# A change to a kernel

A Trainium2 kernel in raw Bass. Each change is traced through the code before it is run; then its result is given, and at the end why.

## The inputs

From the reference program:

~~~python
D_MODEL = 2048
BATCH = 1
SEQ = 256
DEPTH = 1
N_MIXERS = 2
EPS = 1e-6
ML_HEADS = 8
ML_DQK = 128
ML_DV = 256
ML_CHUNK = 64
GATE_CAP = 15.0
SW_HEADS = 32
SW_KV_HEADS = 4
SW_HEAD_DIM = 64
SW_WINDOW = 128
SW_BLOCK = 128
D_FF = 5632
CONV_WIDTH = 3
kernel_name = "hybrid_mlstm_swa_convffn_adaln"
_drawn_inputs = setup_inputs
def setup_inputs(seed: int = 0) -> dict:
    key = jax.random.key(seed)
    ks = jax.random.split(key, 24)
    D, F = D_MODEL, D_FF
    H = ML_HEADS
    ml_in = 2 * H * ML_DQK + 2 * H * ML_DV + 2 * H
    sw_in = (SW_HEADS + 2 * SW_KV_HEADS) * SW_HEAD_DIM
    def nrm(k, shape, scale):
        return jax.random.normal(k, shape, jnp.float32) * scale
    f_bias = jnp.linspace(3.0, 6.0, H, dtype=jnp.float32)
    gate_bias = jnp.concatenate([nrm(ks[4], (H,), 0.1), f_bias + nrm(ks[5], (H,), 0.1)])
    return {
        "x": nrm(ks[0], (BATCH, SEQ, D), 1.0),
        "c": nrm(ks[1], (BATCH, D), 1.0),
        "l0_w_mod": nrm(ks[2], (D, 6 * D), 0.5 * D ** -0.5),
        "l0_b_mod": nrm(ks[3], (6 * D,), 0.01),
        "l0_w_in": nrm(ks[6], (D, ml_in), D ** -0.5),
        "l0_gate_bias": gate_bias,
        "l0_h_norm": 1.0 + nrm(ks[7], (H * ML_DV,), 0.02),
        "l0_w_out": nrm(ks[8], (H * ML_DV, D), (H * ML_DV) ** -0.5),
        "l0_w_up": nrm(ks[9], (D, 2 * F), D ** -0.5),
        "l0_conv_w": nrm(ks[10], (CONV_WIDTH, 2 * F), CONV_WIDTH ** -0.5),
        "l0_conv_b": nrm(ks[11], (2 * F,), 0.01),
        "l0_w_down": nrm(ks[12], (F, D), F ** -0.5),
        "l1_w_mod": nrm(ks[13], (D, 6 * D), 0.5 * D ** -0.5),
        "l1_b_mod": nrm(ks[14], (6 * D,), 0.01),
        "l1_w_qkv": nrm(ks[15], (D, sw_in), D ** -0.5),
        "l1_q_norm": 1.0 + nrm(ks[16], (SW_HEAD_DIM,), 0.02),
        "l1_k_norm": 1.0 + nrm(ks[17], (SW_HEAD_DIM,), 0.02),
        "l1_sinks": nrm(ks[18], (SW_HEADS,), 1.0),
        "l1_w_out": nrm(ks[19], (SW_HEADS * SW_HEAD_DIM, D), (SW_HEADS * SW_HEAD_DIM) ** -0.5),
        "l1_w_up": nrm(ks[20], (D, 2 * F), D ** -0.5),
        "l1_conv_w": nrm(ks[21], (CONV_WIDTH, 2 * F), CONV_WIDTH ** -0.5),
        "l1_conv_b": nrm(ks[22], (2 * F,), 0.01),
        "l1_w_down": nrm(ks[23], (F, D), F ** -0.5),
    }
def setup_inputs(seed=0):
    import zlib
    import numpy as np
    out = dict(_drawn_inputs(seed))
    spreads = {}
    factors = {'l0_b_mod': 4.938, 'l0_h_norm': 78.974, 'l0_conv_b': 87.613}
    for name, (base, spread) in spreads.items():
        noise = np.random.default_rng([zlib.crc32(name.encode()), seed]).standard_normal(out[name].shape)
        drawn = base * np.exp(spread * noise) if base else spread * noise
        out[name] = __import__('jax').numpy.asarray(drawn.astype(out[name].dtype))
    for name, factor in factors.items():
        out[name] = (out[name] * factor).astype(out[name].dtype)
    return out
~~~

## The kernel

This version passes the check below. Parts that the changes do not touch are left out, as marked.

~~~python
import concourse.bass as bass
from concourse import mybir
from contextlib import ExitStack
def hybrid_mlstm_convffn_adaln_kernel(nc, x_d, c_d, w_mod, b_mod, w_in, gate_bias, h_norm, w_out,
                                      w_up, conv_w, conv_b, w_down, out_d):
    f32 = mybir.dt.float32
    f32r = mybir.dt.float32r
    ALU = mybir.AluOpType
    ACT = mybir.ActivationFunctionType
    ds = bass.ds
    P = 128
    SEQ, D = x_d.shape[1], x_d.shape[2]
    TB = SEQ // P
    KT = D // P
    H = gate_bias.shape[0] // 2
    DV = h_norm.shape[0] // H
    DK = (w_in.shape[1] - 2 * H * DV - 2 * H) // (2 * H)
    F = w_down.shape[0]
    FT = F // P
    COL_K, COL_V, COL_O, COL_G = H * DK, 2 * H * DK, 2 * H * DK + H * DV, 2 * H * DK + 2 * H * DV
    EPS, GATE_CAP = 1e-6, 15.0
# ... lines 22 to 26 left out
    PAIRS = (K_FIRST // 2, (KT - K_FIRST) // 2)
# ... lines 28 to 66 left out
    with ExitStack() as ctx:
        def sem(name):
            return ctx.enter_context(nc.semaphore(name))
        KB = 1024
# ... lines 71 to 79 left out
        acc = place("acc", [P, 2, D], 80 * KB)
# ... lines 81 to 86 left out
        xnT = hm_full[:, :, 1, :]
# ... lines 88 to 135 left out
        scale_p = place("scale_p", [P, KT], tail + 7680)
        shift_p = place("shift_p", [P, KT], tail + 7744)
# ... lines 138 to 141 left out
        ps = ctx.enter_context(nc.psum_tensor("ps", [P, 8, 512], f32))
# ... lines 143 to 165 left out
        colsum_done = sem("colsum_done")
# ... lines 167 to 169 left out
        sc_made = sem("sc_made")
# ... lines 171 to 177 left out
        y_last, z_made, diag_made, rstd_row, t_made = (sem("y_last"), sem("z_made"), sem("diag_made"),
# ... lines 179 to 250 left out
        def _(sp):
# ... lines 252 to 339 left out
            def load_down_chunk(n, first):
                for q in range(first, 4):
# ... lines 342 to 370 left out
        def _(pool):
# ... lines 372 to 384 left out
            def clear_acc(n):
                nc.gpsimd.memset(acc[:, n % 2, :], 0.0).then_inc(acc_cleared, 1)
                pool.wait_ge(acc_cleared, n + 1)
                col = MOD_ORDER[n]
                pool.dma_start(acc[0:1, n % 2, :], b_mod[col:col + D].rearrange("(a n) -> a n", a=1))\
                    .then_inc(acc_ready[n % 2], 16)
            pool.wait_ge(sq_made, TB)
            nc.gpsimd.tensor_scalar(ms, ss, 1.0 / D, EPS, ALU.mult, ALU.add).then_inc(ms_made, 1)
            pool.wait_ge(ms_made, 1)
            nc.gpsimd.tensor_tensor(rstd, ms, minus_half, ALU.pow).then_inc(rstd_made, 1)
            pool.wait_ge(colsum_done, 4)
            clear_acc(2)
            pool.wait_ge(colsum_done, 6)
            clear_acc(3)
# ... lines 399 to 409 left out
                pool.wait_ge(exp_made, 2 * h + 2)
                own = weights[:].rearrange("p (b t) -> p b t", b=3)[:, 0:3:2, :]
                nc.gpsimd.affine_select(out=own, in_=own, compare_op=ALU.is_ge, fill=0.0, base=0,
                                        pattern=[[0, 2], [1, P]], channel_multiplier=-1)\
                         .then_inc(masked, 1)
            def head(h):
                pool.wait_ge(h_ms_made, 2 * h + 2)
                wait_from_1(pool, gated_made, 2 * h)
                nc.gpsimd.tensor_tensor(h_scale, h_ms, minus_half, ALU.pow).then_inc(h_scale_made, 1)
                pool.wait_ge(tanh_made, h + 1)
                nc.gpsimd.tensor_scalar(o_sig[:], o_sig[:], 0.5, 0.5, ALU.mult, ALU.add)\
                         .then_inc(sig_made, 1)
                if h + 1 < H:
                    mask(h + 1)
            nc.gpsimd.memset(v[:, :, :, DV], 1.0).then_inc(v_ones, 1)
            pool.wait_ge(m_made, 1)
            pool.dma_start(m_rows_d[:, :], m_row[:]).then_inc(m_out, 16)
            pool.wait_ge(m_out, 16)
            for h in range(H):
                pool.dma_start(m_bc[h][:], m_rows_d[h, :].partition_broadcast(P)).then_inc(m_bc_in[h], 16)
            mask(0)
            for h in range(5):
                head(h)
            pool.wait_ge(g_summed, 4)
            clear_acc(4)
            for h in range(5, H):
                head(h)
            def add_y(i):
                for t in range(TB):
                    pool.wait_ge(y_scaled, 4 + 2 * i + t + 1)
                    part = x[:, t, ds(i * QUARTER, QUARTER)]
                    nc.gpsimd.tensor_tensor(part, part, y_tmp[:, t, :], ALU.add).then_inc(x_added, 1)
            for t in range(TB):
                pool.wait_ge(x_in[t], 32)
# ... lines 444 to 453 stand in the diff
                        pair = F_TILE[n] + k
                        part = ds((2 * i + k) * SEQ, SEQ)
                        pool.wait_ge(silu_made, 2 * i + pair + 1)
                        pool.wait_ge(conv_done, 4 * i + 2 * pair + 2)
                        nc.gpsimd.tensor_tensor(act_full[:, k, :], conv_gate[:, k, :],
                                                conv_val[:, k, :], ALU.mult).then_inc(prod_made, 1)
                        pool.wait_ge(prod_made, 2 * i + pair + 1)
                        pool.wait_ge(act_hi_made, 2 * i + pair + 1)
                        nc.gpsimd.tensor_tensor(act_lo[:, part], act_full[:, k, :],
                                                act_hi[:, part].bitcast(f32), ALU.subtract)\
                                 .then_inc(pair_done, 1)
        @block.scalar
        def _(act):
            def split_hi(v, plus=0):
                if v >= 2 * N_UNITS:
                    return
                if v < V_OUT:
                    act.wait_ge(half_in[v % 8], 16 * (v // 8 + 1))
                elif v % 2 == 0:
                    act.wait_ge(raw_in[v // 2 % 4], 16 * ((v - V_OUT) // 8 + 1) + 2 * plus)
                nc.scalar.activation(w_hi[:, v % 4, :],
                                     raw[:, v // 2 % 4, (v % 2) * HALF:(v % 2 + 1) * HALF],
                                     ACT.Copy).then_inc(w_hi_made, 1)
            def slot_hi(p):
                wait_from_1(act, half_done, p)
                split_hi(p + 3)
            def first_half(u, plus=0):
                act.wait_ge(half_done, 2 * u + 1 + plus)
                split_hi(2 * u + 4, plus)
            def second_half(u, plus=0):
                act.wait_ge(half_done, 2 * u + 2 + plus)
            def sums_of_squares():
                for t in range(TB):
                    nc.scalar.activation(xn0[:, t, :], x[:, t, :], ACT.Square,
                                         accum_out=ss[:, t:t + 1]).then_inc(sq_made, 1)
            def normalise(n):
                act.wait_ge(rstd_made, n + 1)
                for t in range(TB):
                    nc.scalar.activation(xn0[:, t, :], x[:, t, :], ACT.Copy,
                                         scale=rstd[:, t:t + 1]).then_inc(xn_made, 1)
            def copy_xT0():
                for g in range(KT // 2):
                    act.wait_ge(xT_ready, g + 1)
                    nc.scalar.activation(xnT[:, 2 * g:2 * g + 2, :],
                                         ps[:, 4 + g % 4, :].rearrange("p (k t) -> p k t", k=2),
                                         ACT.Copy).then_inc(xT_copied, 1)
            def modulate_hi(n, first, last):
                for k in range(first, last):
                    nc.scalar.activation(hm_hi[:, k, :], xnT[:, k, :], ACT.Identity,
                                         bias=shift_p[:, k:k + 1], scale=scale_p[:, k:k + 1])\
# ... lines 504 to 515 left out
            nc.scalar.activation(cT[:], ps[:, 0, 0:KT], ACT.Copy).then_inc(params_made, 1)
            for n in range(2):
                col = MOD_ORDER[n]
                act.wait_ge(acc_cleared, n + 1)
                act.dma_start(acc[0:1, n, :], b_mod[col:col + D].rearrange("(a n) -> a n", a=1))\
# ... lines 521 to 526 left out
            nc.scalar.activation(hnT[:], ps[:, 1, 0:KT], ACT.Copy).then_inc(params_made, 1)
            act.wait_ge(params_T, 3)
            nc.scalar.activation(cvT[:], ps[:, 2, 0:4 * 2 * FT], ACT.Copy).then_inc(params_made, 1)
            copy_xT0()
            def scale_shift(n, count, src, out, plus_one):
                act.wait_ge(colsum_done, count)
                if plus_one:
                    nc.scalar.activation(out, src, ACT.Copy, bias=1.0).then_inc(sc_made, 1)
                else:
                    nc.scalar.activation(out, src, ACT.Copy).then_inc(sc_made, 1)
            def store_strip(m):
                for b in range(2):
                    nc.scalar.activation(strip_sums(0, m)[b], bank_heads(0, m, b), ACT.Copy)\
                             .then_inc(evac0, 1)
            def seed_strip(m):
# ... lines 542 to 547 left out
                for b in range(2):
                    nc.scalar.activation(bank_heads(1, m, b), strip_sums(1, m)[b], ACT.Copy)\
                             .then_inc(seeded, 1)
            def take_strip(m):
                for b in range(2):
                    nc.scalar.activation(strip_sums(1, m)[b], bank_heads(1, m, b), ACT.Copy)\
# ... lines 554 to 556 left out
            def copy_kqT(s):
# ... lines 558 to 560 left out
                for b in range(2):
                    nc.scalar.activation(kq[:, f + 2 * b:f + 2 * b + 2, :],
                                         ps[:, b, :].rearrange("p (f t) -> p f t", f=2), ACT.Copy)\
# ... lines 564 to 566 left out
            scale_shift(0, 1, ps[:, SUM_BANK[0], 0:K_FIRST], scale_p[:, 0:K_FIRST], True)
            scale_shift(1, 2, ps[:, SUM_BANK[1], 0:K_FIRST], shift_p[:, 0:K_FIRST], False)
            act.wait_ge(sc_made, 2)
# ... lines 570 to 575 left out
            for p in range(V_PASS1):
# ... lines 577 to 581 left out
                if p == V_PASS1 - 2:
                    scale_shift(0, 4, ps[:, SUM_BANK[0], K_FIRST:KT], scale_p[:, K_FIRST:KT], True)
                    scale_shift(1, 6, ps[:, SUM_BANK[1], K_FIRST:KT], shift_p[:, K_FIRST:KT], False)
                    act.wait_ge(sc_made, 4)
# ... lines 586 to 600 left out
            def copy_g_bc(b, count, bank):
                act.wait_ge(g_summed, count)
                nc.scalar.activation(g_bc[:, b * QUARTER:(b + 1) * QUARTER], ps[:, bank, :],
                                     ACT.Copy).then_inc(g_copied, 1)
            def attend(e):
                if e == 0:
                    act.wait_ge(g_ready, 1)
                    nc.scalar.activation(f_row[:], ps[F_ROW0:F_ROW0 + H, 2, 0:SEQ], ACT.Copy)\
                             .then_inc(f_copied, 1)
                    act.wait_ge(gb_scaled, 1)
                    nc.scalar.activation(th_i[:], ps[0:H, 2, 0:SEQ], ACT.Tanh, bias=gate_b15[:, 0:1],
                                         scale=1.0 / GATE_CAP).then_inc(th_made, 1)
                    act.wait_ge(f_copied, 1)
                    nc.scalar.activation(f_row[:], f_row[:], ACT.Tanh, bias=gate_b15[:, 1:2],
                                         scale=1.0 / GATE_CAP).then_inc(th_made, 1)
                    nc.scalar.preload_act_table_set("natural_log_exp_and_others")
                if e == 1:
                    act.wait_ge(th_made, 2)
                    nc.scalar.activation(f_row[:], f_row[:], ACT.Exp, scale=-GATE_CAP)\
# ... lines 620 to 627 left out
                if e == 4:
                    nc.scalar.preload_act_table_set("exp_and_others")
                    act.wait_ge(aem_ready, 1)
                    nc.scalar.activation(a_em[:, 0:2, :].rearrange("p a h -> p (a h)"), ps[:, 0, 0:2 * H],
                                         ACT.Copy).then_inc(aem_made, 1)
                    nc.scalar.activation(a_em[:, 2:4, :].rearrange("p a h -> p (a h)"),
                                         ps[:, 0, 2 * H:4 * H], ACT.Square, scale=EPS ** 0.5)\
                             .then_inc(aem_made, 1)
                h = head_at(e, E_PV + 2)
                if h is not None:
                    act.wait_ge(evac1, 2 * (4 + 2 * (h // 2) + 2))
                    wait_from_1(act, gated_made, 2 * h)
                    nc.scalar.activation(o_sig[:], o_acc[:, h, :, :], ACT.Tanh, scale=0.5)\
                             .then_inc(tanh_made, 1)
                h = head_at(e, E_SCORES + 1)
                if h is not None:
# ... lines 644 to 647 left out
                    nc.scalar.activation(weights[:, 0:SEQ], m_bc[h][:], ACT.Exp,
                                         bias=a_em[:, 0, h:h + 1], scale=-1.0).then_inc(exp_made, 1)
                    nc.scalar.activation(weights[:, SEQ:SEQ + P], m_bc[h][:, P:SEQ], ACT.Exp,
                                         bias=a_em[:, 1, h:h + 1], scale=-1.0).then_inc(exp_made, 1)
                h = head_at(e, E_PV + 1)
                if h is not None:
                    act.wait_ge(pv_done, h + 1)
                    wait_from_1(act, h_ms_made, 2 * h)
                    nc.scalar.activation(den_sq, ps[:, 2:4, DV], ACT.Square, scale=EPS ** 0.5)\
                             .then_inc(den_sq_made, 1)
                    for t in range(TB):
                        nc.scalar.activation(h_junk[:, t, :], ps[:, 2 + t, 0:DV], ACT.Square,
                                             scale=float(DV) ** -0.5, accum_out=h_ss[:, t:t + 1])\
                                 .then_inc(h_ss_made, 1)
                h = head_at(e, E_HT + 1)
                if h is not None:
                    act.wait_ge(hT_ready, h + 1)
                    for j in range(2):
                        nc.scalar.activation(o_hi[:, (2 * h + j) * SEQ:(2 * h + j + 1) * SEQ],
                                             ps[:, 0, j * SEQ:(j + 1) * SEQ], ACT.Copy,
                                             scale=hnT[:, 2 * h + j:2 * h + j + 1])\
                                 .then_inc(o_hi_made, 1)
                b, rest = divmod(e - E_GATE - 1, E_HEAD)
                if rest == 0 and 0 <= b < 4:
                    act.wait_ge(exp_made, (4, 8, 10, 12)[b])
                    copy_g_bc(b, b + 1, 1)
            for p in range(V_VO, V_OUT):
                slot_hi(p)
                if (p - V_VO) % PAIRS[1] == 0:
                    take_strip(STRIPS + 4 + (p - V_VO) // PAIRS[1] - 1)
                if p - V_PASS1 in KQ_COPY:
                    copy_kqT(KQ_COPY.index(p - V_PASS1))
                attend(p - V_VO)
            def squares(q, t):
                act.wait_ge(x_added, 2 + 2 * q + t + 1)
                if q:
                    act.wait_ge(sq_made, TB + 2 * (q - 1) + t + 1)
                nc.scalar.activation(sq_junk[:, t * QUARTER:(t + 1) * QUARTER],
                                     x[:, t, q * QUARTER:(q + 1) * QUARTER], ACT.Square,
                                     scale=float(D) ** -0.5, accum_out=ss_quarter[:, t, q:q + 1])\
                         .then_inc(sq_made, 1)
            def take_z(q):
                act.wait_ge(xT_ready, KT // 2 + q + 1)
                if q == 2:
                    act.wait_ge(mod_done, 2 + 3 * KT)
                for j in range(4):
# ... lines 694 to 715 stand in the diff
                if f in (20, 23, 29):
                    take_z((20, 23, 29).index(f))
# ... lines 718 to 723 stand in the diff
            def take_y(n, q):
                if n:
                    act.wait_ge(y_seeded, 2 * (4 * (n - 1) + q) + 2)
                for t in range(TB):
                    nc.scalar.activation(y_acc[:, t, q * QUARTER:(q + 1) * QUARTER],
                                         ps[:, 2 * (q % 2) + t, :], ACT.Copy).then_inc(y_taken, 1)
            def seed_y(n, q):
                act.wait_ge(y_taken, 2 * (4 * (n - 1) + q) + 2)
                if n == 2 and q >= 2:
                    act.wait_ge(y_scaled, 4 + 8 + 2 * (q - 2) + 2)
                else:
                    act.wait_ge(y_taken, 2 * (4 * n + q - 2) + 2)
                for t in range(TB):
                    nc.scalar.activation(ps[:, 2 * (q % 2) + t, :],
                                         y_acc[:, t, q * QUARTER:(q + 1) * QUARTER], ACT.Copy)\
                             .then_inc(y_seeded, 1)
            for n, tiles in enumerate(CHUNKS):
                with act.Fori(0, tiles // 2) as i:
                    for r in range(4):
                        u, pair = U_UP[n] + r, F_TILE[n] + r // 2
                        w = 2 * F_TILE[n] + r
                        dst = (conv_val if r % 2 else conv_gate)[:, r // 2, :]
                        col = 2 * i + (FT if r % 2 else 0) + pair
                        first_half(u, 8 * i)
                        if r % 2:
                            act.wait_ge(conv_done, 4 * i + w)
                            nc.scalar.activation(conv_gate[:, r // 2, :], conv_gate[:, r // 2, :],
                                                 ACT.Silu).then_inc(silu_made, 1)
                        second_half(u, 8 * i)
                        if w >= 2:
                            act.wait_ge(conv_done, 4 * i + w - 1)
                        nc.scalar.activation(up_sum[:, r % 2, :], ps[:, 4 + r, SEQ:2 * SEQ], ACT.Copy)\
                                 .then_inc(low_taken, 1)
                        split_hi(2 * u + 5, 8 * i)
                        act.wait_ge(up_made, 4 * i + w + 1)
                        act.wait_ge(pair_done, 2 * i + pair + 1)
                        nc.scalar.activation(dst, up_sum[:, r % 2, :], ACT.Identity,
                                             bias=cvT[:, ds(col + 3 * 2 * FT, 1)],
                                             scale=cvT[:, ds(col + 2 * 2 * FT, 1)])\
# ... lines 763 to 785 left out
        def _(dve):
# ... lines 787 to 794 left out
            def add_mod(m, tile, plus=0):
# ... lines 796 to 800 left out
                part = acc[:, chunk % 2, :]
                nc.vector.scalar_tensor_tensor(out=part, in0=src,
                                               scalar=cT[:, ds(tile, 1)], in1=part,
                                               op0=ALU.mult, op1=ALU.add).then_inc(mod_done, 1)
# ... lines 805 to 808 left out
            def add_m0(i):
# ... lines 810 to 813 left out
                part = acc[:, n, 0:M0_COLS]
                for j in m0_adds(i):
                    wait_from_1(dve, m0_used, m0_added(i - 1)[0] + m0_adds(i).index(j))
                    nc.vector.scalar_tensor_tensor(out=part, in0=m0[:, i % 8, j * M0_COLS:(j + 1) * M0_COLS],
                                                   scalar=cT[:, rt + j:rt + j + 1], in1=part,
                                                   op0=ALU.mult, op1=ALU.add).then_inc(m0_used, 1)
            def add_m1(i):
# ... lines 821 to 823 left out
                part = acc[:, n, M0_COLS:D]
                nc.vector.scalar_tensor_tensor(out=part, in0=m1[:, i % 3, :],
                                               scalar=cT[:, i % KT:i % KT + 1], in1=part,
                                               op0=ALU.mult, op1=ALU.add).then_inc(m1_used, 1)
            def modulate_lo(n, first, last):
                for k in range(first, last):
                    dve.wait_ge(hm_hi_made, n * KT + k + 1)
                    nc.vector.tensor_scalar(xnT[:, k, :], xnT[:, k, :], scale_p[:, k:k + 1],
                                            shift_p[:, k:k + 1], ALU.mult, ALU.add)\
                             .then_inc(hm_scaled, 1)
                    dve.wait_ge(hm_scaled, n * KT + k + 1)
                    nc.vector.tensor_tensor(hm_lo[:, k, :], xnT[:, k, :],
                                            hm_hi[:, k, :].bitcast(f32), ALU.subtract)\
                             .then_inc(hm_made, 1)
            for n in range(2):
                nc.vector.memset(acc[:, n, :], 0.0).then_inc(acc_cleared, 1)
            dve.wait_ge(gb_in, 32)
            nc.vector.tensor_scalar(gate_b15, gate_b, 1.0 / GATE_CAP, None, ALU.mult)\
# ... lines 842 to 847 left out
            dve.wait_ge(sc_made, 2)
# ... lines 849 to 854 left out
            for p in range(V_PASS1):
# ... lines 856 to 858 left out
                if p >= V_PASS1 - 2:
                    if p == V_PASS1 - 2:
                        dve.wait_ge(sc_made, 4)
# ... lines 862 to 869 left out
            def attend(e):
                if e == 1:
                    dve.wait_ge(lf_made, 1)
                    dve.wait_ge(consts_made, 4)
                    nc.vector.tensor_tensor_scan(neg_b[:], ones_row[:], neg_lf[:], 0.0, ALU.mult,
                                                 ALU.add).then_inc(b_made, 1)
                    dve.wait_ge(b_made, 1)
                    nc.vector.scalar_tensor_tensor(out=a_row[:], in0=th_i[:], scalar=GATE_CAP,
                                                   in1=neg_b[:], op0=ALU.mult, op1=ALU.add)\
# ... lines 879 to 886 left out
                if h is not None:
# ... lines 888 to 890 left out
                    nc.vector.scalar_tensor_tensor(out=probs[:], in0=ps[:, 1, 0:SEQ + P],
                                                   scalar=float(DK) ** -0.5, in1=weights[:],
                                                   op0=ALU.mult, op1=ALU.mult).then_inc(probs_made, 1)
# ... lines 894 to 904 left out
                if h is not None:
# ... lines 906 to 908 left out
                    for t in range(TB):
                        nc.vector.scalar_tensor_tensor(out=gated[:, t, :], in0=ps[:, 2 + t, 0:DV],
                                                       scalar=h_scale[:, t:t + 1], in1=o_sig[:, t, :],
                                                       op0=ALU.mult, op1=ALU.mult)\
                                 .then_inc(gated_made, 1)
                h = head_at(e, E_HT + 1)
                if h is not None:
                    dve.wait_ge(o_hi_made, 2 * h + 2)
                    for j in range(2):
                        k = 2 * h + j
                        nc.vector.scalar_tensor_tensor(out=o_lo[:, k * SEQ:(k + 1) * SEQ],
# ... lines 920 to 922 left out
                                                       op0=ALU.mult, op1=ALU.subtract)\
# ... lines 924 to 928 left out
            def scale_y(yq, unit_end):
                bank = 4 + 2 * (yq % 2)
                dve.wait_ge(half_done, 2 * unit_end + 2)
                dve.wait_ge(g_copied, 4)
                for t in range(TB):
                    dve.wait_ge(x_added, 2 * yq + t + 1)
                    nc.vector.tensor_tensor(y_tmp[:, t, :], ps[:, bank + t, :],
                                            g_bc[:, yq * QUARTER:(yq + 1) * QUARTER], ALU.mult)\
                             .then_inc(y_scaled, 1)
            def finish(q):
                part = slice(q * QUARTER, (q + 1) * QUARTER)
                dve.wait_ge(g_copied, 8)
                for t in range(TB):
# ... lines 942 to 945 left out
                    elif q == 3:
                        dve.wait_ge(half_done, 2 * N_UNITS)
                    dve.wait_ge(x_added, 2 * (4 + q) + t + 1)
                    nc.vector.tensor_tensor(y_tmp[:, t, :], ps[:, 2 * (q % 2) + t, :], g_bc[:, part],
                                            ALU.mult).then_inc(y_scaled, 1)
                    dve.wait_ge(y_scaled, 4 + 2 * (4 + q) + t + 1)
                    nc.vector.tensor_tensor(x[:, t, part], x[:, t, part], y_tmp[:, t, :], ALU.add)\
                             .then_inc(x_added, 1)
            for f in range(31):
                split_lo(V_OUT + f + 3)
                attend(V_OUT + f - V_VO)
                if f in (14, 16, 24):
                    q = (14, 16, 24).index(f)
                    scale_y(q, U_OUT + f // 2 - 1)
                add_due_mods(V_OUT + f)
            last = slice(3 * QUARTER, 4 * QUARTER)
            for t in range(TB):
                if t == 0:
                    dve.wait_ge(y_last, 1)
                else:
                    dve.wait_ge(half_done, V_OUT + 32)
                dve.wait_ge(x_added, 2 * (3) + t + 1)
                nc.vector.tensor_tensor(y_tmp[:, t, :], ps[:, 6 + t, :], g_bc[:, last], ALU.mult)\
                         .then_inc(y_scaled, 1)
                dve.wait_ge(y_scaled, 4 + 2 * (3) + t + 1)
                nc.vector.tensor_tensor(x[:, t, last], x[:, t, last], y_tmp[:, t, :], ALU.add)\
                         .then_inc(x_added, 1)
            dve.wait_ge(eps_set, 1)
            dve.wait_ge(sq_made, TB + 4 * TB)
            nc.vector.reduce_sum(ms, ss_quarter[:], mybir.AxisListType.X).then_inc(ss_summed, 1)
            dve.wait_ge(rstd_made, 2)
            for t in range(TB):
                nc.vector.tensor_scalar(rstd_diag[:, t, :], ident[:], rstd[:, t:t + 1], None, ALU.mult)\
                         .then_inc(diag_made, 1)
# ... lines 980 to 994 stand in the diff
                if k >= 2:
                    shift_lo(k - 2)
                if k == 4:
                    split_lo(V_OUT + 35)
            def add_g2(tile, plus):
                dve.wait_ge(acc_ready[1], 16 * 2)
                dve.wait_ge(mod_in[0], 16 * (MOD_WIDE // 2 + WIDE_LOADS + tile + 1) + 16 * plus)
                dve.wait_ge(mod_done, 2 + 3 * KT + tile + plus)
                nc.vector.scalar_tensor_tensor(out=acc[:, 1, :], in0=mod_raw[:, 0, :],
                                               scalar=cT[:, ds(tile + plus, 1)], in1=acc[:, 1, :],
                                               op0=ALU.mult, op1=ALU.add).then_inc(mod_done, 1)
            for n, tiles in enumerate(CHUNKS):
                with dve.Fori(0, tiles // 2) as i:
                    for r in range(4):
                        u, k = U_UP[n] + r, r // 2
                        w = 2 * F_TILE[n] + r
                        pair = F_TILE[n] + k
                        buf = (conv_val if r % 2 else conv_gate)[:, k, :]
                        col = 2 * i + (FT if r % 2 else 0) + pair
                        split_lo(2 * u + 4, 8 * i)
                        if (n, r) in ((0, 2), (1, 0)):
                            add_g2(n * KT // 2, i)
                        dve.wait_ge(low_taken, 4 * i + w + 1)
                        total = up_sum[:, r % 2, :]
                        nc.vector.tensor_tensor(total, ps[:, 4 + r, 0:SEQ], total, ALU.add)\
                                 .then_inc(up_made, 1)
                        split_lo(2 * u + 5, 8 * i)
                        dve.wait_ge(conv_base, 4 * i + w + 1)
                        nc.vector.scalar_tensor_tensor(out=buf[:, 1:SEQ], in0=total[:, 0:SEQ - 1],
                                                       scalar=cvT[:, ds(col + 2 * FT, 1)],
                                                       in1=buf[:, 1:SEQ], op0=ALU.mult, op1=ALU.add)\
                                 .then_inc(tap1_made, 1)
                        dve.wait_ge(tap1_made, 4 * i + w + 1)
                        nc.vector.scalar_tensor_tensor(out=buf[:, 2:SEQ], in0=total[:, 0:SEQ - 2],
                                                       scalar=cvT[:, ds(col, 1)],
                                                       in1=buf[:, 2:SEQ], op0=ALU.mult, op1=ALU.add)\
                                 .then_inc(conv_done, 1)
                        if r % 2:
                            dve.wait_ge(silu_made, 2 * i + pair + 1)
                            dve.wait_ge(conv_done, 4 * i + w + 1)
                            nc.vector.tensor_tensor(act_hi[:, ds((2 * i + k) * SEQ, SEQ)],
                                                    conv_gate[:, k, :], conv_val[:, k, :], ALU.mult)\
# ... lines 1037 to 1046 left out
        def _(pe):
            mm = nc.tensor.matmul
            def up_hi(w, v, k, stop=False):
                j = k % (KT // 2)
                both = hm[:, k, :, :].rearrange("p a t -> p (a t)")
                return mm(ps[:, 4 + w % 4, :], w_hi[:, v % 4, j * P:(j + 1) * P], both, start=(k == 0),
                          stop=stop, skip_group_check=True)
            def up_lo(w, v, k, stop=False):
                j = k % (KT // 2)
                return mm(ps[:, 4 + w % 4, 0:SEQ], w_lo[:, v % 4, j * P:(j + 1) * P], hm_hi[:, k, :],
# ... lines 1057 to 1073 left out
            def b_half(u, half, banks, group, groups, act_hi3, act_lo3, clear=True):
                v = 2 * u + half
                pe.wait_ge(raw_done, RAW0 + v + 1)
                for j in range(2):
                    k = 4 * group + 2 * half + j
                    first, final = k == 0 and clear, k == 4 * groups - 1
                    hi = w_hi[:, v % 4, j * QUARTER:(j + 1) * QUARTER]
                    lo = w_lo[:, v % 4, j * QUARTER:(j + 1) * QUARTER]
                    for t in range(TB):
# ... lines 1083 to 1085 left out
                        mm(out, s_hi, hi, start=first, stop=False, skip_group_check=True)
                        mm(out, s_hi, lo, start=False, stop=False, skip_group_check=True)
                        last = mm(out, s_lo, hi, start=False, stop=final, skip_group_check=True)
                last.then_inc(half_done, 1)
            def last_unit(u, banks, k0, act_hi3, act_lo3):
                pe.wait_ge(raw_done, RAW0 + 2 * u + 2)
                for t in range(TB):
                    out = ps[:, banks + t, :]
                    for j in range(4):
# ... lines 1095 to 1098 left out
                        mm(out, s_hi, hi, start=False, stop=False, skip_group_check=True)
                        mm(out, s_hi, lo, start=False, stop=False, skip_group_check=True)
                        last = mm(out, s_lo, hi, start=False, stop=(j == 3), skip_group_check=True)
# ... lines 1102 to 1104 left out
                        last.then_inc(y_last, 1)
            def in_half(vh):
                n, m, kp = strip_of(vh)
                bank = strip_banks(m)
                first, final = (0, 2 * PAIRS[0] - 1) if n == 0 else (2 * PAIRS[0], KT - 1)
                if 2 * kp == first and m >= 2:
                    if n == 0:
                        pe.wait_ge(evac0, 2 * (m - 1))
                    else:
                        pe.wait_ge(seeded, 2 * (m - STRIPS + 1))
                if m % STRIPS == 0:
                    pe.wait_ge(hm_made, 2 * kp + 2)
                pe.wait_ge(raw_done, RAW0 + vh + 1)
                for i in range(2):
                    k = 2 * kp + i
                    hi = w_hi[:, vh % 4, i * QUARTER:(i + 1) * QUARTER]
                    lo = w_lo[:, vh % 4, i * QUARTER:(i + 1) * QUARTER]
                    for t in range(TB):
                        out = ps[:, bank + t, :]
                        s_hi = hm_hi[:, k, t * P:(t + 1) * P]
                        s_lo = hm_lo[:, k, t * P:(t + 1) * P]
                        mm(out, s_hi, hi, start=(k == 0), stop=False, skip_group_check=True)
                        mm(out, s_hi, lo, start=False, stop=False, skip_group_check=True)
                        last = mm(out, s_lo, hi, start=False, stop=(k == final),
                                  skip_group_check=True)
                last.then_inc(half_done, 1)
            def transpose_kq(s):
                kind, j = PASS[1][s]
                pe.wait_ge(evac1, 2 * s + 2)
                wait_from_1(pe, kqT_copied, 2 * s)
                for i in range(4):
                    f = (H if kind == "Q" else 0) + 4 * j + i
                    for t in range(TB):
                        c0 = (i % 2) * SEQ + t * P
# ... lines 1139 to 1147 stand in the diff
                mm(ps[:, bank, :], ones[:], acc[:, n % 2, b * QUARTER:(b + 1) * QUARTER],
                   start=True, stop=True).then_inc(g_summed, 1)
            def transpose_x0():
                pe.wait_ge(xn_made, TB)
                for g in range(KT // 2):
                    wait_from_1(pe, xT_copied, g - 3)
                    for j in range(2):
                        for t in range(TB):
                            k = 2 * g + j
                            last = nc.tensor.transpose(
                                ps[:, 4 + g % 4, j * SEQ + t * P:j * SEQ + (t + 1) * P],
                                xn0[:, t, k * P:(k + 1) * P], ident[:])
                    last.then_inc(xT_ready, 1)
            pe.wait_ge(consts_made, 4)
            pe.wait_ge(silu_c, 1)
            nc.tensor.transpose(ps[:, 0, 0:KT], c_rows[:], ident[0:KT, 0:KT]).then_inc(params_T, 1)
            pe.wait_ge(hn_in, 16)
            nc.tensor.transpose(ps[:, 1, 0:KT], hn_rows[:], ident[0:KT, 0:KT]).then_inc(params_T, 1)
            pe.wait_ge(cv_in, 32)
            for j in range(4):
                last = nc.tensor.transpose(ps[:, 2, j * 2 * FT:(j + 1) * 2 * FT], cv_rows[:, j, :],
                                           ident[0:2 * FT, 0:2 * FT])
            last.then_inc(params_T, 1)
            def sum_m0(i):
                n, rt = i // 8, 2 * (i % 8)
                pe.wait_ge(m0_in[i % 8], 16 * (n + 1))
                for k in range(K_FIRST):
                    last = mm(ps[:, SUM_BANK[n], k:k + 1], m0[:, i % 8, k * P:(k + 1) * P],
                              cT[:, rt:rt + 1], start=(rt == 0 and k == 0), stop=False,
                              skip_group_check=True)
                last.then_inc(m0_summed, 1)
            pe.wait_ge(params_made, 1)
            sum_m0(0)
            sum_m0(2)
            transpose_x0()
            for n in range(2):
# ... lines 1184 to 1186 left out
                column_sums(n, SUM_BANK[n], 0, K_FIRST, start=False)
            for p in range(V_PASS1):
                in_half(p)
                for n, at in ((0, 24), (1, V_PASS1 - 3)):
                    if p == at:
                        pe.wait_ge(m1_used, KT * (n + 1))
                        pe.wait_ge(sc_made, 2)
                        column_sums(n, SUM_BANK[n], K_FIRST, K_FIRST + 5)
                    elif p == at + 1:
                        column_sums(n, SUM_BANK[n], K_FIRST + 5, KT)
            for p in range(V_PASS1, V_VO):
                in_half(p)
                if p - V_PASS1 in KQ_TURN:
                    if p - V_PASS1 == KQ_TURN[0]:
                        pe.wait_ge(sc_made, 4)
# ... lines 1202 to 1206 left out
            for k in range(KT):
                c0 = k // 8 * 2 * F_ROW0 + k % 8 * H
                hi, lo = wg_hi[:, c0:c0 + F_ROW0 + H], wg_lo[:, c0:c0 + F_ROW0 + H]
                mm(out, hi, hm_hi[:, k, :], start=(k == 0), stop=False)
                mm(out, hi, hm_lo[:, k, :], start=False, stop=False)
                last = mm(out, lo, hm_hi[:, k, :], start=False, stop=(k == KT - 1))
            last.then_inc(g_ready, 1)
            def attend(e):
                if e == 3:
# ... lines 1216 to 1218 left out
                    for j, row in ((0, a_row), (1, em_row)):
                        for t in range(TB):
                            c0 = (2 * j + t) * H
                            last = mm(ps[:, 0, c0:c0 + H], row[:, t * P:(t + 1) * P], ident[0:H, 0:H],
# ... lines 1223 to 1237 left out
                if h is not None:
# ... lines 1239 to 1243 left out
                    mm(ps[:, 2, 0:DV + 1], probs[:, 0:P], v[:, h, 0, :], start=True, stop=True)
                    mm(ps[:, 3, 0:DV + 1], probs[:, P:SEQ], v[:, h, 0, :], start=True, stop=False)
                    mm(ps[:, 3, 0:DV + 1], probs[:, SEQ:SEQ + P], v[:, h, 1, :], start=False, stop=True)\
# ... lines 1247 to 1253 left out
                if h is not None:
# ... lines 1255 to 1259 left out
                    mm(ps[:, 1, 0:SEQ], kq[:, h, 0:P], kq[:, H + h, :], start=True, stop=True)
                    mm(ps[:, 1, SEQ:SEQ + P], kq[:, h, P:SEQ], kq[:, H + h, P:SEQ], start=True, stop=True)\
                        .then_inc(scores_made, 1)
            for p in range(V_VO, V_OUT):
                in_half(p)
                if p - V_PASS1 in KQ_TURN:
                    transpose_kq(KQ_TURN.index(p - V_PASS1))
                attend(p - V_VO)
            o_hi3 = o_hi[:].rearrange("p (k t) -> p k t", k=KT)
            o_lo3 = o_lo[:].rearrange("p (k t) -> p k t", k=KT)
            def transpose_quarter(q):
                pe.wait_ge(x_added, 2 + 2 * q + 2)
                if q:
                    pe.wait_ge(z_made, 4 * q)
                else:
                    pe.wait_ge(gated_made, 2 * H)
                for j in range(4):
                    k = 4 * q + j
                    for t in range(TB):
                        c0 = (j % 2) * SEQ + t * P
                        last = nc.tensor.transpose(ps[:, 2 + j // 2, c0:c0 + P],
                                                   x[:, t, k * P:(k + 1) * P], ident[:])
                last.then_inc(xT_ready, 1)
            for r in range(16):
                q, g = OUT_ORDER[r]
                if g == 0:
                    if q < 2:
                        pe.wait_ge(evac1, 2 * (STRIPS - 1 + q))
                    else:
                        pe.wait_ge(y_scaled, 4 + 2 * (q - 1))
                pe.wait_ge(o_made, 4 * g + 4)
                if r == 15:
                    last_unit(U_OUT + 15, 6, 12, o_hi3, o_lo3)
                    continue
                for half in range(2):
                    b_half(U_OUT + r, half, 4 + 2 * (q % 2), g, 4, o_hi3, o_lo3)
# ... lines 1296 to 1317 stand in the diff
                for k in range(KT):
                    pe.wait_ge(hm_made, KT + k + 1)
                    if k == KT // 2:
                        pe.wait_ge(raw_done, RAW0 + 2 * u + 4)
                    for r in range(2):
                        up_hi(r, 2 * (u + r) + k // (KT // 2), k)
                    for r in range(2):
                        last = up_lo(r, 2 * (u + r) + k // (KT // 2), k, stop=(k == KT - 1))
                        if r == 0 and k in (KT // 2 - 1, KT - 1):
                            last.then_inc(half_done, 1)
                last.then_inc(half_done, 2)
            act_hi3 = act_hi[:].rearrange("p (k t) -> p k t", k=16)
            act_lo3 = act_lo[:].rearrange("p (k t) -> p k t", k=16)
            first_up_units(U_UP[0])
            for r in range(2, 4):
                up_unit(U_UP[0] + r, r)
            for n, tiles in enumerate(CHUNKS):
                with pe.Fori(int(n == 0), tiles // 2) as i:
                    for r in range(4):
                        up_unit(U_UP[n] + r, 2 * F_TILE[n] + r, 8 * i)
                groups = tiles // 4
                for r in range(tiles):
                    q, group = r // groups, r % groups
                    if group == 0:
                        if n:
                            pe.wait_ge(y_seeded, 2 * (4 * (n - 1) + q) + 2)
                        elif q >= 2:
                            pe.wait_ge(y_taken, 2 * (q - 2) + 2)
                    pe.wait_ge(pair_done, 2 + F_TILE[n] + 4 * group + 4)
                    if U_DOWN[n] + r == N_UNITS - 1:
                        last_unit(U_DOWN[n] + r, 2 * (q % 2), 4 * group, act_hi3, act_lo3)
                        continue
                    for half in range(2):
                        b_half(U_DOWN[n] + r, half, 2 * (q % 2), group, groups, act_hi3, act_lo3,
                               clear=(n == 0))
# ... lines 1353 to 1376 left out
~~~

## The check

Each version is built for the chip and then run in the instruction-level simulator with its race detector on. The run must end, and the outputs must be finite and agree with the reference within bounds. A version can fail by a data race, a semaphore race, a deadlock, NaN or inf, wrong values, a read of memory that it has not written, or a refusal by the build. The simulator fills memory that was never written with NaN and refuses most reads of bytes that still belong to an earlier tile.

## Change 1, to the kernel above

~~~diff
--- before.py
+++ after.py
@@ -444,10 +444,10 @@
             nc.gpsimd.memset(ss_quarter[:, :, 4], EPS).then_inc(eps_set, 1)
             with pool.Fori(0, 3) as i:
                 add_y(i)
-            pool.wait_ge(colsum_done, 10)
-            clear_acc(5)
             pool.wait_ge(ss_summed, 1)
             nc.gpsimd.tensor_tensor(rstd, ms, minus_half, ALU.pow).then_inc(rstd_made, 1)
+            pool.wait_ge(colsum_done, 9)
+            clear_acc(5)
             for n, tiles in enumerate(CHUNKS):
                 with pool.Fori(0, tiles // 2) as i:
                     for k in range(2):
@@ -694,22 +694,22 @@
                     k = 4 * q + j
                     nc.scalar.activation(xnT[:, k, :],
                                          ps[:, 2 + j // 2, (j % 2) * SEQ:(j % 2 + 1) * SEQ],
-                                         ACT.Copy, scale=scale_p[:, k:k + 1]).then_inc(z_made, 1)
+                                         ACT.Copy).then_inc(z_made, 1)
             for f in range(33):
                 if f == 31:
                     squares(3, 0)
                 if f == 32:
                     squares(3, 1)
                     take_z(3)
-                    scale_shift(4, 12, ps[:, 1, 0:KT], shift_p[:], False)
-                    act.wait_ge(sc_made, 6)
+                    scale_shift(3, 10, ps[:, 1, 0:KT // 2], scale_p[:, 0:KT // 2], True)
+                    scale_shift(4, 10, ps[:, 1, KT:KT + KT // 2], shift_p[:, 0:KT // 2], False)
+                    act.wait_ge(sc_made, 7)
                 slot_hi(V_OUT + f)
                 if f == 0:
                     take_strip(2 * STRIPS - 1)
                 attend(V_OUT + f - V_VO)
                 if f == 13:
-                    scale_shift(3, 10, ps[:, 1, 0:KT], scale_p[:], True)
-                    act.wait_ge(sc_made, 5)
+                    scale_shift(3, 8, ps[:, 1, KT // 2:KT], scale_p[:, KT // 2:KT], True)
                 if f in (17, 19, 27):
                     for t in range(TB):
                         squares((17, 19, 27).index(f), t)
@@ -718,6 +718,9 @@
                 if f == 18:
                     nc.scalar.preload_act_table_set("silu_and_others")
             for k in range(KT):
+                if k == KT // 4:
+                    scale_shift(4, 11, ps[:, 2, 0:KT // 2], shift_p[:, KT // 2:KT], False)
+                    act.wait_ge(sc_made, 8)
                 act.wait_ge(t_made, k + 1)
                 nc.scalar.activation(hm_hi[:, k, :], xnT[:, k, :], ACT.Identity,
                                      bias=shift_p[:, k:k + 1]).then_inc(hm_hi_made, 1)
@@ -980,15 +983,18 @@
             split_lo(V_OUT + 34)
             def normalise(k):
                 dve.wait_ge(z_made, k + 1)
-                nc.vector.tensor_tensor(xnT[:, k, :], xnT[:, k, :], ps[:, 0, 0:SEQ], ALU.mult)\
+                nc.vector.scalar_tensor_tensor(out=xnT[:, k, :], in0=xnT[:, k, :], scalar=scale_p[:, k:k + 1],
+                                               in1=ps[:, 0, 0:SEQ], op0=ALU.mult, op1=ALU.mult)\
                          .then_inc(t_made, 1)
             def shift_lo(k):
+                if k == KT // 2:
+                    dve.wait_ge(sc_made, 8)
                 dve.wait_ge(hm_hi_made, KT + k + 1)
                 nc.vector.scalar_tensor_tensor(out=hm_lo[:, k, :], in0=xnT[:, k, :],
                                                scalar=shift_p[:, k:k + 1], in1=hm_hi[:, k, :].bitcast(f32),
                                                op0=ALU.add, op1=ALU.subtract).then_inc(hm_made, 1)
             dve.wait_ge(rstd_row, 1)
-            dve.wait_ge(sc_made, 6)
+            dve.wait_ge(sc_made, 7)
             for k in range(KT + 2):
                 if k < KT:
                     normalise(k)
@@ -1139,9 +1145,9 @@
                         last = nc.tensor.transpose(ps[:, i // 2, c0:c0 + P], kq_rows[:, f, t, :],
                                                    ident[:])
                 last.then_inc(kqT_ready, 1)
-            def column_sums(n, bank, first, last_k, start=True):
+            def column_sums(n, bank, first, last_k, start=True, at=0):
                 for k in range(first, last_k):
-                    last = mm(ps[:, bank, k:k + 1], acc[:, n % 2, k * P:(k + 1) * P],
+                    last = mm(ps[:, bank, at + k:at + k + 1], acc[:, n % 2, k * P:(k + 1) * P],
                               ones[:, 0:1], start=start, stop=True, skip_group_check=not start)
                 last.then_inc(colsum_done, 1)
             def gate_row(n, b, bank):
@@ -1296,22 +1302,24 @@
                     attend(V_OUT + 2 * r + half - V_VO)
                     if 2 * r + half in (18, 21, 27):
                         transpose_quarter((18, 21, 27).index(2 * r + half))
-                    if 4 <= r < 6:
-                        if r == 4 and half == 0:
+                    if r == 4:
+                        if half == 0:
                             pe.wait_ge(mod_done, 2 + 2 * KT)
                             pe.wait_ge(g_copied, 4)
-                        k = 4 * (2 * (r - 4) + half)
+                        k = KT // 2 + 4 * half
                         column_sums(3, 1, k, k + 4)
+            pe.wait_ge(sc_made, 5)
+            column_sums(3, 1, 0, KT // 2)
+            transpose_quarter(3)
             pe.wait_ge(mod_done, 2 + 3 * KT)
-            pe.wait_ge(sc_made, 5)
-            column_sums(4, 1, 0, KT // 2)
-            transpose_quarter(3)
-            column_sums(4, 1, KT // 2, KT)
+            column_sums(4, 1, 0, KT // 2, at=KT)
             pe.wait_ge(diag_made, 2)
             pe.wait_ge(o_made, 2 * H)
             for t in range(TB):
                 last = mm(ps[:, 0, t * P:(t + 1) * P], ones[:], rstd_diag[:, t, :], start=True, stop=True)
             last.then_inc(rstd_row, 1)
+            pe.wait_ge(z_made, KT)
+            column_sums(4, 2, KT // 2, KT, at=-(KT // 2))
             pe.wait_ge(y_scaled, 4 + 8)
             def first_up_units(u):
                 pe.wait_ge(raw_done, RAW0 + 2 * u + 3)
~~~

### Trace

1. The hunks in order.
 - Pool: `clear_acc(5)` (`acc[:, 1, :]`) moves behind the second `rstd`, and its wait goes from `colsum_done` 10 to 9.
 - ACT `take_z`: `scale=scale_p` is dropped.
 - ACT f loop: one scale read at f == 13 becomes columns 8:16 after count 8. At f == 32 the scale columns 0:8 and shift columns 0:8 come from bank 1 (0:8 and 16:24) after count 10. The waits on `sc_made` change.
 - ACT k loop: at k == 4, shift columns 8:16 come from bank 2, columns 0:8, after count 11.
 - DVE: `normalise` multiplies by `scale_p` too; waits on `sc_made` 7 and, in `shift_lo(8)`, 8.
 - PE: `column_sums` gets `at`; sums of chunk 3 are split between r == 4 and after the loop; sums of chunk 4 go to bank 1 and bank 2.

2. Counts of `colsum_done`. The n loop gives 1 and 2. `V_PASS1` gives 3, 4 (n=0) and 5, 6 (n=1). At r == 4, half 0 has k = 8 (columns 8..11) and gives 7. Half 1 has k = 12 (columns 12..15) and gives 8. After the loop `column_sums(3, 1, 0, KT // 2)` gives 9. `column_sums(4, 1, 0, 8, at=KT)` gives 10, and the bank 2 call gives 11. The waits in the changed lines are 8, 9, 10, 10, 11, and all are reachable. Waits in the omitted SP lines cannot be seen.

3. Counts of `sc_made`. Four come before the output phase, 5 at f == 13, 6 and 7 at f == 32, 8 at k == 4. All come from ACT, a strict FIFO queue according to the Trainium skill's tensor engine page. PE waits 5, DVE waits 7 and then 8, ACT waits 7 and 8. Can increment 6 meet PE's wait for 5? It needs `colsum_done` 10, which PE issues only after that wait, so it cannot.

4. Indices. `at + k` for k = 0..7 with at = 16 gives columns 16..23. ACT reads `ps[:, 1, KT:KT + KT // 2]`, which is 16:24. For bank 2, k = 8..15 with at = -8 gives columns 0..7, and ACT reads `ps[:, 2, 0:KT // 2]` into `shift_p[:, 8:16]`. Chunk 3 has at = 0: columns 8..15 are read at count 8, columns 0..7 at count 10. The earlier calls use at = 0 and are unchanged. No slice start is negative.

5. Does any `start=True` destroy a sum in the same bank? The PSUM page says that `first_mm` clears bits over the bank, not data. Each column here is one matmul with start and stop, and nothing accumulates later. Columns 0:8 therefore survive the sums into 16:24.

6. Bank 1 between engines. At r == 4 the write follows `pe.wait_ge(g_copied, 4)`, so the `copy_g_bc` reads are over. ACT reads columns 8:16 after count 8. The next PE write is `column_sums(3, 1, 0, ...)`, after `pe.wait_ge(sc_made, 5)`, so that read is complete. ACT then waits for 10, not 9, before reading 0:8, which keeps it off the bank while PE writes 16:24. PE next touches bank 1 in the down units, behind `pair_done`, which depends on hm and thus on ACT having passed those reads. Whether `attend` still uses bank 1 between r = 4 and f = 13 lies in partly omitted lines. The earlier version already held chunk 3 sums there from r = 4 until f == 13, and the new span of columns 8:16 ends no later.

7. Bank 2. `transpose_quarter(3)` writes banks 2 and 3, and ACT reads them in `take_z(3)`. `pe.wait_ge(z_made, KT)` needs 16, and four `take_z` calls of four give exactly 16, so the last read has finished. DVE meanwhile reads bank 0 only. ACT reads bank 2 after 11, and PE's next writes go to banks 4 and up until the down units. No conflict follows.

8. Deadlock at the phase change. PE: `sc_made` 5 comes from ACT f == 13, which needs count 8 from r == 4. Then `transpose_quarter(3)` waits `x_added` 10 and `z_made` 12. ACT's `take_z(2)` waits `mod_done` 2+3*KT, which DVE supplies in its f loop independently of this PE point. ACT f == 32 runs `squares(3, 1)`, `take_z(3)`, then waits for 10. PE reaches 10 after `mod_done`, with no need of later ACT work. `diag_made` needs `rstd_made` 2, from Pool behind `ss_summed`, from DVE behind `sq_made`, all issued by ACT before `take_z(3)`. Pool no longer waits on column sums in front of that `rstd`. The wait on `z_made` 16 follows `rstd_row` and depends on nothing newer.

9. The split k loop. ACT runs k = 0..3 with t_made 1..4. At k == 4 it waits for count 11, which PE posts after `rstd_row` and `z_made`. DVE runs ahead until `shift_lo(k - 2)` needs hm_hi: `shift_lo(2)` at k = 4 uses hm_hi of k = 2, and `shift_lo(4)` at k = 6 waits for ACT k = 4, which itself needs t_made 5, already given. `shift_lo(8)` runs at DVE k = 10 after `sc_made` 8. ACT's first bias from the upper half is at k = 8, after its own wait for 8. The cycle does not exist.

10. `scale_p` reads moved to DVE. Written: 8:16 at increment 5, 0:8 at increment 6. DVE waits 7 before `normalise(0)`, so all 16 columns are ready, and even k = 15 finds its scale. Nothing visible writes `scale_p` afterwards. Its placement at `tail + 7680` is next to `shift_p` at `tail + 7744`, 64 bytes each, and most of the other placements are left out. Value: (xT · scale) · rstd equals the old (xT · scale) · rstd, and the plain copy in `take_z` is compensated.

11. Legality of `scalar_tensor_tensor` with SBUF in0, a [P, 1] SBUF scalar and in1 in PSUM: only one tensor input is in PSUM, as the PSUM page requires. There is one SBUF tensor input, so no quadrant problem.

12. `acc`. `clear_acc(5)` memsets `acc[:, 1, :]`; count 9 is the last reader of chunk 3. `add_g2` waits `acc_ready[1]` 32; the ACT bias DMA's semaphore in the startup loop is omitted, and the clear still precedes its own bias DMA. Chunk 3 is complete at `mod_done` 2+2*KT, waited at r == 4, before both halves. Chunk 4 in `acc[:, 0, :]` is read later now, up to count 11. The writes that may now overlap include xnT, hm_hi and hm_lo; those buffers were also live with `acc` in the first modulation, so they do not share its bytes.

13. Weighing. No fault appears in the printed lines. The riskiest new access is the chunk 4 sums into bank 2, where z had just been read; `pe.wait_ge(z_made, KT)` closes it. What is left is the omitted SP code and placements. The forecast is a pass.

Verdict before the run: it passes the check (chance of passing: 88 in 100).

### Result

The version passed the check.

## Why change 1 passed

A near version failed with a data race:

~~~text
PsumBankConflict: PSUM bank conflict (core 0): Activation READ(ps) and the earlier PE WRITE(ps) both use PSUM bank 1, partitions 0-31, and nothing orders them: the earlier instruction is PE instruction #1870 and engine Activation is only synchronized with PE instructions through #1862.
Prior Instruction I-6493 :  PE Matmult out=[dt.float32@ps_set+535:[[4096, 128], [1, 1]]] in=[dt.float32@ones_102_set:[[128, 128], [1, 1]], dt.float32@acc_55_set+896:[[4096, 128], [1, 128]]] start_tensor_calc=True stop_tensor_calc=True tile_size=(128, 128) tile_position=(0, 0)  update:S[colsum_done]++1
[cut]
~~~

From that version to this one:

~~~diff
--- before.py
+++ after.py
@@ -702,5 +702,5 @@
                     squares(3, 1)
                     take_z(3)
-                    scale_shift(3, 9, ps[:, 1, 0:KT // 2], scale_p[:, 0:KT // 2], True)
+                    scale_shift(3, 10, ps[:, 1, 0:KT // 2], scale_p[:, 0:KT // 2], True)
                     scale_shift(4, 10, ps[:, 1, KT:KT + KT // 2], shift_p[:, 0:KT // 2], False)
                     act.wait_ge(sc_made, 7)
~~~

`column_sums(4, 1, 0, KT // 2, at=KT)` writes bank 1, columns 16 to 23, while ACT has still to read columns 0 to 7 of that bank, the scale sums of chunk 3. The columns are disjoint, but the bank and its partitions are the same. The PSUM page counts a TensorE write beside a ScalarE read of one bank × quadrant as a collision even at disjoint columns, and the message reports the same conflict. That rule decides the case.

`scale_shift(3, 10, ps[:, 1, 0:KT // 2], ...)` keeps it right. `colsum_done` reaches 9 with the last chunk 3 sum. It reaches 10 only on the eighth matmul of the chunk 4 call, so the read starts after every column-sum write of chunks 3 and 4 to bank 1.

The near version waited for 9 there. Its message names the PE write at `ps_set+535`, which is 512 + 23, bank 1 column 23, from `acc_55_set+896` (k = 7), with `colsum_done` incremented: the matmul that brings the count to 10. PE #1870 lies eight past #1862. That fits eight chunk 4 sums after the last transpose of `transpose_quarter(3)`, the point up to which `take_z(3)` had synchronized ACT. The ACT reader is likely the chunk 3 scale read, since the message does not print it and the count on that read is the only difference.

On a chip. No chip run of this version is shown, and a pass in the simulator leaves that open.

The trace in hindsight. The forecast was right. Step 6 decided it: "ACT then waits for 10, not 9" gives the same reason that the near version's run shows. The last step ranks the bank 2 sums as the riskiest access; the shown failure lies in bank 1, which step 6 closes.

Step 8 is false in "Pool no longer waits on column sums in front of that `rstd`": the waits for `colsum_done` 4 and 6 still stand earlier on Pool's queue. Only the wait for 10 moved behind it, as 9, and the argument survives.

Steps 2, 6, 10 and 12 leaned on left-out lines: SP's waits, `attend`'s use of bank 1 and the placements. The pass settles these for the simulator only.

To carry over. When a change puts a second set of column sums into a PSUM bank that another engine has yet to read, check that the read waits for the last write of that set too, not only for the write of its own columns, or that the second set waits for the read.
